# A change to a kernel

A Trainium2 kernel in raw Bass. Each change is traced through the code before it is run; then its result is given, and at the end why.

## The inputs

From the reference program:

~~~python
D_MODEL = 1024
BATCH = 1
SEQ = 256
DEPTH = 1
N_HEADS = 8
HEAD_DIM = 64
ATTN_WIDTH = N_HEADS * HEAD_DIM
CONV_WIDTH = D_MODEL // 2
CONV_KERNEL = 31
MOBA_BLOCK = 256
MOBA_TOPK = 3
Q_CHUNK = 64
D_FF = 4 * D_MODEL
EPS = 1e-6
IN_COLS = 3 * ATTN_WIDTH + 2 * CONV_WIDTH + 2 * D_MODEL
kernel_name = "hybrid_moba_conformer_conv_block"
_drawn_inputs = setup_inputs
def setup_inputs(seed: int = 0) -> dict:
    key = jax.random.key(seed)
    ks = jax.random.split(key, 20)
    n = jax.random.normal
    f = jnp.float32
    return {
        "x": n(ks[0], (BATCH, SEQ, D_MODEL), f),
        "g_mix": 1.0 + 0.02 * n(ks[1], (DEPTH, D_MODEL), f),
        "w_in": n(ks[2], (DEPTH, D_MODEL, IN_COLS), f) * D_MODEL ** -0.5,
        "b_glu": 0.02 * n(ks[3], (DEPTH, 2 * CONV_WIDTH), f),
        "w_dw": n(ks[4], (DEPTH, CONV_KERNEL, CONV_WIDTH), f) * CONV_KERNEL ** -0.5,
        "b_dw": 0.02 * n(ks[5], (DEPTH, CONV_WIDTH), f),
        "ln_g": 1.0 + 0.02 * n(ks[6], (DEPTH, CONV_WIDTH), f),
        "ln_b": 0.02 * n(ks[7], (DEPTH, CONV_WIDTH), f),
        "w_conv_pw": n(ks[8], (DEPTH, CONV_WIDTH, D_MODEL), f) * CONV_WIDTH ** -0.5,
        "b_conv_pw": 0.02 * n(ks[9], (DEPTH, D_MODEL), f),
        "w_attn_up": n(ks[10], (DEPTH, ATTN_WIDTH, D_MODEL), f) * ATTN_WIDTH ** -0.5,
        "w_out": n(ks[11], (DEPTH, D_MODEL, D_MODEL), f) * D_MODEL ** -0.5,
        "g_ffn": 1.0 + 0.02 * n(ks[12], (DEPTH, D_MODEL), f),
        "w_ff1": n(ks[13], (DEPTH, D_MODEL, D_FF), f) * D_MODEL ** -0.5,
        "w_ff2": n(ks[14], (DEPTH, D_FF, D_MODEL), f) * D_FF ** -0.5,
        "g_final": 1.0 + 0.02 * n(ks[15], (D_MODEL,), f),
    }
def setup_inputs(seed=0):
    import zlib
    import numpy as np
    out = dict(_drawn_inputs(seed))
    spreads = {}
    factors = {'g_mix': 6.01,
     'b_glu': 8.0,
     'b_dw': 12.966,
     'ln_g': 26.14,
     'ln_b': 26.5,
     'b_conv_pw': 18.977,
     'g_ffn': 8.832,
     'g_final': 8.102}
    for name, (base, spread) in spreads.items():
        noise = np.random.default_rng([zlib.crc32(name.encode()), seed]).standard_normal(out[name].shape)
        drawn = base * np.exp(spread * noise) if base else spread * noise
        out[name] = __import__('jax').numpy.asarray(drawn.astype(out[name].dtype))
    for name, factor in factors.items():
        out[name] = (out[name] * factor).astype(out[name].dtype)
    return out
~~~

## The kernel

This version passes the check below. Parts that the changes do not touch are left out, as marked.

~~~python
from contextlib import ExitStack
import concourse.bass as bass
from concourse import mybir
P = 128
T = 256
TT = T // P
D = 1024
KD = D // P
HEADS, HD = 8, 64
A = HEADS * HD
C = D // 2
CC = C // P
TAPS = 31
F = 4 * D
W = 512
HK = 4
# ... lines 17 to 19 left out
SLOTS = 4
# ... lines 21 to 25 left out
ORDER = [3, 4, 0, 1, 2, 5, 6, 7, 8]
UG, Q, K, V, GA, GC = 1, 2, 3, 4, 5, 7
U_ATTN = 2 * len(ORDER)
U_CONV = U_ATTN + 2
# ... lines 30 to 32 left out
U_LOOP = U_FF + 2
U_LAST = U_LOOP + 4 * (FB - 1)
UNITS = U_LAST + 2
assert U_LOOP % SLOTS == 0
# ... lines 37 to 54 stand in the diff
ALU = mybir.AluOpType
ACT = mybir.ActivationFunctionType
AX = mybir.AxisListType
V_BGLU, V_BDW, V_LNG, V_LNB, V_GFFN = 0, 8, 12, 16, 20
VROWS = 28
DW_ROWS = 112
def conv_share(step):
    first = sum(CONV_AT[m] for m in CONV_AT if m < step)
    return range(first, first + CONV_AT.get(step, 0))
def conv_before(m):
    tap, c = CONV[m]
    return CONV.index((tap - 1, c)) if tap > 1 else None
def build(nc, x, g_mix, w_in, b_glu, w_dw, b_dw, ln_g, ln_b, w_conv_pw, b_conv_pw,
# ... lines 68 to 75 left out
    wff2_v = w_ff2.rearrange("l (f c p) n -> (l f) p c n", p=P, c=HK)
    def unit_source(n):
        if n < U_ATTN:
            b, half = divmod(n, 2)
            rows = win_v[:, HK * half:HK * half + HK]
            return rows[:, :, ORDER[b] * W:ORDER[b] * W + W]
# ... lines 82 to 85 left out
        if n < U_FF:
            half, col = divmod(n - U_OUT, 2)
            return wout_v[:, HK * half:HK * half + HK, col * W:col * W + W]
        return wff1_v[:, HK * (n - U_FF):HK * (n - U_FF) + HK, 0:W]
    def glu_source(n, part):
        b, half = divmod(n, 2)
        col = (ORDER[0] + part) * W + b * W // 2
        return win_v[:, HK * half:HK * half + HK, col:col + W // 2]
    with ExitStack() as ctx:
        def sb(name, shape, dt=F32):
            return ctx.enter_context(nc.sbuf_tensor(name, shape, dt))
        def sem(name):
            return ctx.enter_context(nc.semaphore(name))
# ... lines 99 to 112 stand in the diff
        o_t = sb("o_t", [P, CC, T])
        PAD = TAPS - 1
        z = sb("z", [P, CC, PAD + T])
        conv = sb("conv", [P, CC, T])
        zn = sb("zn", [P, TT, C])
        gmix = sb("gmix", [P, KD])
        vec = sb("vec", [P, VROWS])
        dw = sb("dw", [P, TAPS * CC])
# ... lines 121 to 129 left out
        rstd = sb("rstd", [P, 3 + TT, TT])
# ... lines 131 to 137 left out
        psums = sb("psums", [P, PAIRS, 4])
        rinv = sb("rinv", [P, PAIRS, 4])
        root = sb("root", [P, 1])
        gmix_rows = o_t[0:KD, 2, 0:P]
# ... lines 142 to 147 stand in the diff
        ps = ctx.enter_context(nc.psum_tensor("ps", [P, 8, W], F32))
        TB, SB0 = 4, 6
        def x_chunk(k):
            bank = (4, 5, 2, 2, 3, 3, 7, 7)[k]
            return ps[:, bank, k % 2 * T:k % 2 * T + T]
        def tile_chunks(bank, t):
            return ps[:, bank + t, :].rearrange("p (c t) -> p c t", c=4)
        def o_pair():
            return ps[:, TB + 1, T:2 * T]
        def chunks(bank):
            return ps[:, bank:bank + 2, :].rearrange("p b n -> p (b n)").rearrange("p (c t) -> p c t", c=4)
        raw_full = [sem(f"raw_full{i}") for i in range(SLOTS)]
        x_full = [sem(f"x_full{t}") for t in range(TT)]
        first_parts = [sem(f"first_parts{part}") for part in range(2)]
# ... lines 162 to 183 left out
        used = sem("used")
# ... lines 185 to 188 left out
        vec_made = sem("vec_made")
# ... lines 190 to 194 left out
        rstd_made = sem("rstd_made")
        evac = sem("evac")
        gate_made = sem("gate_made")
        glu_tr = sem("glu_tr")
        glu_sig = sem("glu_sig")
# ... lines 200 to 205 stand in the diff
        zn_tr = sem("zn_tr")
        silu_sig = sem("silu_sig")
        silu_lin = sem("silu_lin")
# ... lines 209 to 217 stand in the diff
        masked = sem("masked")
        max_made = sem("max_made")
        nbias_made = sem("nbias_made")
        exp_made = sem("exp_made")
# ... lines 222 to 261 left out
        def _(sp):
            def load(n, source):
                if n >= SLOTS:
                    sp.wait_ge(lo_made, n - SLOTS + 1)
                sp.dma_start(raw[:, n % SLOTS], source).then_inc(raw_full[n % SLOTS], 16)
            def load_halves(n, rows, full):
                for part in range(2):
                    sp.dma_start(raw[:, n, rows, part * W // 2:(part + 1) * W // 2],
                                 glu_source(n, part)[:, rows]).then_inc(full, 16)
            for t in range(TT):
                sp.dma_start(res[:, t], x_v[:, t]).then_inc(x_full[t], 16)
            for part in range(2):
                sp.dma_start(raw[:, 0, 0, part * W // 2:(part + 1) * W // 2],
                             glu_source(0, part)[:, 0]).then_inc(first_parts[part], 16)
# ... lines 276 to 285 left out
            for n in range(4, U_LOOP):
                load(n, unit_source(n))
                if n == 8:
                    sp.dma_start(bias_bc[:], b_conv_pw.to_broadcast([P, D])).then_inc(bias_full, 16)
                if n == U_LOOP - 1:
                    sp.wait_ge(bias_set, 2 * TT)
                    sp.dma_start(gfin_bc[:], g_final.rearrange("(a d) -> a d", a=1).to_broadcast([P, D])).then_inc(bc_full, 16)
            with sp.Fori(0, FB - 1) as i:
                for j in range(4):
                    if j < 2:
                        source = wff1_v[:, HK * j:HK * j + HK, bass.ds(i * W + W, W)]
                    else:
                        source = wff2_v[bass.ds(i, 1), :, :, (j - 2) * W:(j - 1) * W].rearrange("f p c n -> p (f c) n")
                    sp.wait_ge(lo_made, i * 4 + (U_LOOP + j - SLOTS + 1))
# ... lines 300 to 307 left out
        def _(pool):
# ... lines 309 to 319 left out
            pool.wait_ge(const_made, 3)
            def inverse_root(k, source, count):
                pool.wait_ge(ms_made, count)
# ... lines 323 to 328 stand in the diff
        def _(act):
            act.dma_start(gmix_rows, g_mix.rearrange("l (c p) -> (l c) p", p=P)).then_inc(gmix_full, 16)
            for row, v in ((V_BGLU, b_glu), (V_BDW, b_dw), (V_LNG, ln_g), (V_LNB, ln_b), (V_GFFN, g_ffn)):
                rows = v.shape[1] // P
                act.dma_start(o_t[row:row + rows, 0, 0:P], v.rearrange("l (c p) -> (l c) p", p=P)).then_inc(vec_full, 16)
            def high(n):
                act.wait_ge(raw_full[n % SLOTS], raw_count(n))
                if n >= SLOTS:
                    act.wait_ge(used, n - SLOTS + 1)
                part = slice(0, HK) if n > 3 else slice(2, HK)
                nc.scalar.copy(w_hi[:, n % SLOTS, part], raw[:, n % SLOTS, part]).then_inc(hi_made, 1)
            act.wait_ge(zero_made, 1)
            nc.scalar.activation(first_sig[:], zero_b[:, 0:1], ACT.Sigmoid)
            def square_input(t):
                nc.scalar.activation(nat[:, t], res[:, t], ACT.Square, accum_out=sq_sum[:, 0, t:t + 1]).then_inc(sq_made, 1)
            act.wait_ge(gmix_tr, 1)
            nc.scalar.copy(gmix[:], ps[:, SB0, 0:KD]).then_inc(gmix_made, 1)
            act.wait_ge(gmix_made, 1)
            for pair in range(4):
                for k in (2 * pair, 2 * pair + 1):
                    act.wait_ge(x_tr, 1 if k == 0 else pair + 2)
                    nc.scalar.activation(a_hi[:, k], x_chunk(k), ACT.Copy, scale=gmix[:, k:k + 1]).then_inc(xt_hi, 1)
                if pair == 0:
                    act.wait_ge(first_full, 32)
                    nc.scalar.copy(w_hi[:, 0, 1], raw[:, 0, 1]).then_inc(first_hi[1], 1)
                if pair == 1:
                    high(0)
                if pair == 2:
                    act.wait_ge(second_full, 32)
                    nc.scalar.copy(w_hi[:, 1, 0:2], raw[:, 1, 0:2]).then_inc(second_hi, 1)
            high(1)
            act.wait_ge(third_full, 32)
            nc.scalar.copy(w_hi[:, 2, 0:2], raw[:, 2, 0:2]).then_inc(third_hi, 1)
# ... lines 362 to 366 left out
            act.wait_ge(fourth_full, 32)
            nc.scalar.copy(w_hi[:, 3, 0:2], raw[:, 3, 0:2]).then_inc(fourth_hi, 1)
            def queries_out():
# ... lines 370 to 387 stand in the diff
                    g, col = divmod(b - GA, 2)
                    dst, fn = gates[:, g, :, col * W:col * W + W], ACT.Sigmoid
                for t in range(TT):
# ... lines 391 to 398 stand in the diff
                    nc.scalar.activation(probs[:, 256 * h:256 * h + 256], ps[:, SB0 + h, 0:256], ACT.Exp,
                                         bias=nbias[:, p, h:h + 1], scale=q_scale[:, 1:2], accum_out=psums[:, p, h:h + 1])
                for h in range(2):
                    last = nc.scalar.activation(probs[:, 512 + 128 * h:640 + 128 * h], ps[:, SB0 + h, 256:384],
                                                ACT.Exp, bias=nbias[:, p, 2 + h:3 + h], scale=q_scale[:, 0:1],
                                                accum_out=psums[:, p, 2 + h:3 + h])
                last.then_inc(exp_made, 1)
            def normalise(p):
                act.wait_ge(rinv_made, p + 1)
                act.wait_ge(exp_made, p + 1)
                for h in range(2):
                    part = probs[:, 256 * h:256 * h + 256]
                    nc.scalar.activation(part, part, ACT.Copy, scale=rinv[:, p, h:h + 1])
                for h in range(2):
                    part = probs[:, 512 + 128 * h:640 + 128 * h]
                    last = nc.scalar.activation(part, part, ACT.Copy, scale=rinv[:, p, 2 + h:3 + h])
                last.then_inc(norm_made, 1)
            def o_out(p):
                act.wait_ge(pv_done, p + 1)
                nc.scalar.copy(o_t[:, p], o_pair()).then_inc(ot_made, 1)
            def probs_out(p):
                act.wait_ge(p_tr, p + 1)
# ... lines 421 to 426 stand in the diff
                    act.wait_ge(m_attn, 2 * col + t + 1)
                    nc.scalar.copy(ps[:, 2 * (1 - col) + t], bias_bc[:, col * W:col * W + W]).then_inc(bias_set, 1)
            for n in range(U_LOOP):
                if n == U_ATTN + 1:
                    set_bias(0)
                if n == S_VEC:
                    take(0)
                    act.wait_ge(vec_tr, 1)
                    nc.scalar.copy(vec[:], ps[:, SB0, P:P + VROWS]).then_inc(vec_made, 1)
                    act.wait_ge(dw_tr, 1)
                    nc.scalar.copy(dw[:], ps[:, SB0 + 1, P:P + TAPS * CC]).then_inc(vec_made, 1)
# ... lines 438 to 440 left out
                if n in GLU_AT:
                    act.wait_ge(vec_made, 1)
                    for c in (2 * GLU_AT[n], 2 * GLU_AT[n] + 1):
                        act.wait_ge(glu_tr, c + 1)
                        nc.scalar.activation(conv[:, c], ps[:, TB + c, T:2 * T], ACT.Sigmoid,
                                             bias=vec[:, V_BGLU + CC + c:V_BGLU + CC + c + 1]).then_inc(glu_sig, 1)
                    high(n + AHEAD)
                    act.wait_ge(vec_made, 2)
                    act.wait_ge(const_made, 4)
                    for c in (2 * GLU_AT[n], 2 * GLU_AT[n] + 1):
                        act.wait_ge(z_made, c + 1)
                        nc.scalar.activation(conv[:, c], z[:, c, 0:T], ACT.Identity, scale=dw[:, c:c + 1],
# ... lines 453 to 461 stand in the diff
                if S_ATT + 2 <= n < S_ATT + 2 + PAIRS:
                    o_out(n - S_ATT - 2)
                if S_ATT + 1 <= n <= S_ATT + PAIRS:
# ... lines 465 to 467 left out
                    normalise(n - S_ATT)
                if n == S_ATT + PAIRS - 1:
                    take(GA)
# ... lines 471 to 477 stand in the diff
                    act.wait_ge(ot_made, PAIRS)
                    nc.scalar.copy(b_hi[:, 0:CC], o_t[:]).then_inc(o_hi, 1)
                if n == S_SILU:
                    for c in range(CC):
                        act.wait_ge(zn_tr, 1)
                        nc.scalar.activation(conv[:, c], chunks(SB0)[:, c], ACT.Sigmoid, bias=vec[:, V_LNB + c:V_LNB + c + 1],
                                             scale=vec[:, V_LNG + c:V_LNG + c + 1]).then_inc(silu_sig, 1)
                    for half in range(2):
                        act.wait_ge(silu_made, half + 1)
                        pair = slice(2 * half, 2 * half + 2)
                        nc.scalar.copy(b_hi[:, CC + 2 * half:CC + 2 * half + 2], silu_x[:, pair]).then_inc(cz_hi, 1)
                if n in (U_CONV + 1, U_OUT):
                    col, bank = n - U_CONV - 1, (TB, SB0)[n - U_CONV - 1]
                    for t in range(TT):
                        act.wait_ge(m_tr, 2 * col + t + 1)
                        nc.scalar.copy(a_hi[:, 4 * col:4 * col + 4, t * P:t * P + P], tile_chunks(bank, t)).then_inc(m_hi, 1)
                if n in (U_OUT + 3, U_FF):
                    half = 0 if n == U_OUT + 3 else 1
                    act.wait_ge(h_tr, half + 1)
                    for c in range(4):
                        k = 4 * half + c
                        nc.scalar.activation(b_hi[:, k], chunks(2 - 2 * half)[:, c], ACT.Copy,
                                             scale=vec[:, V_GFFN + k:V_GFFN + k + 1]).then_inc(h_hi, 1)
                if n == U_FF:
                    for t in range(TT):
                        nc.scalar.activation(nat[:, t], res[:, t], ACT.Square,
                                             accum_out=sq_sum[:, 1, t:t + 1]).then_inc(sq_made, 1)
            def cross_out(blocks, units):
                for half in range(2):
                    if half == 0:
                        act.wait_ge(ff1_half, blocks)
                    else:
                        act.wait_ge(used, units)
                    nc.scalar.copy(hid[:, 2 * half:2 * half + 2],
                                   ps[:, TB + 2 * half:TB + 2 * half + 2, T:2 * T]).then_inc(cross_made, 1)
            def hidden_high(dst, blocks):
                act.wait_ge(square_made, blocks)
                nc.scalar.copy(dst[:, 0:4], hid_sq).then_inc(f_hi, 1)
            act.wait_ge(sq_made, 2 * TT)
            act.wait_ge(ms_made, 3)
            act.wait_ge(h_lo, KD)
            for t in range(TT):
                for col in range(2):
                    nc.scalar.activation(ps[:, 2 * t + col], res[:, t, col * W:col * W + W], ACT.Copy,
                                         scale=ms[:, 1, t:t + 1]).then_inc(sums_set, 1)
            cross_out(1, U_LOOP)
            with act.Fori(0, FB - 1) as i:
                for j in range(4):
                    slot = (j + AHEAD_LOOP) % SLOTS
                    act.wait_ge(raw_full[slot], i * 16 + raw_count(U_LOOP + j + AHEAD_LOOP))
                    act.wait_ge(used, i * 4 + (U_LOOP + j + AHEAD_LOOP - SLOTS + 1))
                    nc.scalar.copy(w_hi[:, slot], raw[:, slot]).then_inc(hi_made, 1)
                    if j == 0:
                        act.wait_ge(used, i * 4 + U_LOOP)
# ... lines 532 to 536 left out
            act.wait_ge(used, U_LAST)
            act.wait_ge(sum_made, 2 * FB)
            nc.scalar.copy(ps[:, TB, 0:T], ps[:, 3, T:W]).then_inc(last_moved, 1)
# ... lines 540 to 544 left out
            def last_root():
                act.wait_ge(sq_made, 2 * TT + 5)
                act.wait_ge(mean_part, 3)
                nc.scalar.activation(root[:], sq_sum[:, 2, 4:5], ACT.Sqrt, bias=sq_sum[:, 1, 3:4],
                                     scale=1.0 / D).then_inc(root_made, 1)
            def scaled_out(t, at):
                act.wait_ge(rstd_made, 3 + t)
                act.wait_ge(y_scaled, 2 + 3 * t)
                nc.scalar.activation(res[:, t, at:D], gates[:, 0, t, at:D], ACT.Copy,
                                     scale=rstd[:, 3 + t, 0:1]).then_inc(out_made_act, 1)
# ... lines 555 to 566 left out
        def _(dve):
# ... lines 568 to 572 left out
            def low_pair(n, pair, made):
                part = slice(2 * pair, 2 * pair + 2)
                nc.vector.tensor_tensor(w_lo[:, n, part], raw[:, n, part], w_hi[:, n, part].bitcast(F32),
                                        ALU.subtract).then_inc(made, 1)
            for part in range(2):
                cols = slice(part * W // 2, (part + 1) * W // 2)
                dve.wait_ge(first_parts[part], 16)
                nc.vector.tensor_copy(w_hi[:, 0, 0, cols], raw[:, 0, 0, cols]).then_inc(first_hi[0], 1)
# ... lines 581 to 606 left out
            nc.vector.tensor_scalar(ms[:, 0], sq_sum[:, 0, 0:TT], 1.0 / D, EPS, ALU.mult, ALU.add).then_inc(ms_made, 1)
# ... lines 608 to 611 left out
            def conv_products(step):
                for m in conv_share(step):
                    tap, c = CONV[m]
                    if tap == 1:
                        dve.wait_ge(conv_first, c + 1)
                    else:
                        dve.wait_ge(conv_step, conv_before(m) + 1)
                    w = tap * CC + c
                    nc.vector.scalar_tensor_tensor(out=conv[:, c], in0=z[:, c, tap:tap + T], scalar=dw[:, w:w + 1],
                                                   in1=conv[:, c], op0=ALU.mult, op1=ALU.add).then_inc(conv_step, 1)
            def row_max(p):
                dve.wait_ge(scored, p + 1)
                dve.wait_ge(mask_made, 1)
                diagonals = ps[:, SB0:SB0 + 2, P:3 * P]
                nc.vector.tensor_tensor(diagonals, diagonals, mask[:].rearrange("p (h s) k -> p h (s k)", h=1).to_broadcast([P, 2, 2 * P]),
                                        ALU.add).then_inc(masked, 1)
                dve.wait_ge(masked, p + 1)
                nc.vector.tensor_reduce(smax[:, p, 0:2], ps[:, SB0:SB0 + 2, 0:256], AX.X,
                                        ALU.max).then_inc(max_made, 1)
                nc.vector.tensor_reduce(smax[:, p, 2:4], ps[:, SB0:SB0 + 2, 256:384], AX.X,
# ... lines 632 to 637 stand in the diff
            def tile_products(n, t):
                if t == 0:
                    dve.wait_ge(tile_done, n - U_CONV + 1)
                else:
                    dve.wait_ge(used, n + 1)
            for n in range(U_LOOP):
                if n in GLU_AT:
                    dve.wait_ge(vec_made, 2)
                    for c in (2 * GLU_AT[n], 2 * GLU_AT[n] + 1):
                        dve.wait_ge(glu_sig, c + 1)
                        nc.vector.scalar_tensor_tensor(out=z[:, c, PAD:PAD + T], in0=ps[:, TB + c, 0:T],
                                                       scalar=vec[:, V_BGLU + c:V_BGLU + c + 1], in1=conv[:, c],
                                                       op0=ALU.add, op1=ALU.mult).then_inc(z_made, 1)
                    dve.wait_ge(z_made, 2 * GLU_AT[n] + 2)
                    dve.wait_ge(const_made, 4)
                if n == S_QSCALE:
                    dve.wait_ge(rstd_made, 1)
                    nc.vector.tensor_scalar(q_scale[:], rstd[:, 0, 0:TT], SCALE, None, ALU.mult).then_inc(q_scaled, 1)
                    for at, t in ((0, 1), (2, 0)):
                        nc.vector.tensor_scalar(q_neg[:, at:at + 2], rstd[:, 0, t:t + 1].to_broadcast([P, 2]), -SCALE, None,
                                                ALU.mult).then_inc(q_scaled, 1)
                if n == S_ATT:
# ... lines 660 to 665 stand in the diff
                        nc.vector.bn_stats(stats[:, t], ps[:, TB + t]).then_inc(ln_chain, 1)
                    dve.wait_ge(ln_chain, TT)
                    for t in range(TT):
                        last = nc.vector.bn_aggr(mean_var[:, t], stats[:, t])
                    last.then_inc(zn_made, 1)
                    dve.wait_ge(zn_made, 1)
                    nc.vector.tensor_scalar(ln_var[:], mean_var[:, :, 1], EPS, None, ALU.add).then_inc(ms_made, 1)
                    dve.wait_ge(rstd_made, 2)
                    for t in range(TT):
                        nc.vector.tensor_scalar(zn[:, t], ps[:, TB + t], mean_var[:, t, 0:1], rstd[:, 1, t:t + 1],
                                                ALU.subtract, ALU.mult).then_inc(zn_made, 1)
                if n == S_SILU:
                    dve.wait_ge(zn_tr, 1)
                    for half in range(2):
                        dve.wait_ge(silu_sig, 2 * half + 2)
                        for c in (2 * half, 2 * half + 1):
                            nc.vector.tensor_scalar(silu_x[:, c], chunks(SB0)[:, c], vec[:, V_LNG + c:V_LNG + c + 1],
                                                    vec[:, V_LNB + c:V_LNB + c + 1], ALU.mult, ALU.add).then_inc(silu_lin, 1)
                        dve.wait_ge(silu_lin, 2 * half + 2)
                        pair = slice(2 * half, 2 * half + 2)
                        nc.vector.tensor_tensor(silu_x[:, pair], silu_x[:, pair], conv[:, pair], ALU.mult).then_inc(silu_made, 1)
                    for half in range(2):
                        pair = slice(2 * half, 2 * half + 2)
                        dve.wait_ge(cz_hi, half + 1)
                        nc.vector.tensor_tensor(b_lo[:, CC + 2 * half:CC + 2 * half + 2], silu_x[:, pair],
                                                b_hi[:, CC + 2 * half:CC + 2 * half + 2].bitcast(F32),
                                                ALU.subtract).then_inc(cz_lo, 1)
# ... lines 693 to 699 stand in the diff
                                                gates[:, 0, t, col * W:col * W + W], ALU.mult).then_inc(m_attn, 1)
                if n in (U_CONV + 1, U_OUT):
                    col, bank = n - U_CONV - 1, (TB, SB0)[n - U_CONV - 1]
                    for t in range(TT):
                        dve.wait_ge(m_hi, 2 * col + t + 1)
                        tok = slice(t * P, t * P + P)
                        nc.vector.tensor_tensor(a_lo[:, 4 * col:4 * col + 4, tok], tile_chunks(bank, t),
                                                a_hi[:, 4 * col:4 * col + 4, tok].bitcast(F32),
                                                ALU.subtract).then_inc(m_lo, 1)
                if n in (U_CONV, U_CONV + 1):
                    col = n - U_CONV
                    dve.wait_ge(m_attn, 2 * col + 2)
                    for t in range(TT):
                        tile_products(n, t)
                        g = gates[:, 1, t, col * W:col * W + W]
                        nc.vector.tensor_tensor(g, ps[:, 2 * (1 - col) + t], g, ALU.mult).then_inc(m_conv, 1)
                        dve.wait_ge(m_conv, 2 * col + t + 1)
                        part = nat[:, t, col * W:col * W + W]
                        nc.vector.tensor_tensor(part, part, gates[:, 1, t, col * W:col * W + W], ALU.add).then_inc(merged, 1)
                if n in (U_OUT + 3, U_FF):
                    half = 0 if n == U_OUT + 3 else 1
                    for c in range(4):
                        k = 4 * half + c
                        dve.wait_ge(h_hi, k // 2 * 2 + 2)
                        nc.vector.scalar_tensor_tensor(out=b_lo[:, k], in0=chunks(2 - 2 * half)[:, c],
                                                       scalar=vec[:, V_GFFN + k:V_GFFN + k + 1],
                                                       in1=b_hi[:, k].bitcast(F32), op0=ALU.mult,
                                                       op1=ALU.subtract).then_inc(h_lo, 1)
                if n in (U_OUT + 2, U_OUT + 3):
                    col = n - U_OUT - 2
                    for t in range(TT):
                        tile_products(n, t)
                        part = res[:, t, col * W:col * W + W]
                        nc.vector.tensor_tensor(part, ps[:, 2 * (1 - col) + t], part, ALU.add).then_inc(res2, 1)
                if n == U_FF:
                    dve.wait_ge(sq_made, 2 * TT)
# ... lines 736 to 741 stand in the diff
                    low(n + AHEAD)
                if S_ATT <= n < S_ATT + PAIRS:
                    inverse(n - S_ATT)
                if n != S_OLO:
                    conv_products(n)
                if n == S_OLO:
                    dve.wait_ge(o_hi, 1)
                    nc.vector.tensor_tensor(b_lo[:, 0:CC], o_t[:], b_hi[:, 0:CC].bitcast(F32),
                                            ALU.subtract).then_inc(o_lo, 1)
            def hidden_sum(crosses):
                for half in range(2):
                    pair = slice(2 * half, 2 * half + 2)
                    dve.wait_ge(cross_made, crosses + (half + 1))
                    nc.vector.tensor_tensor(hid[:, pair], ps[:, TB + 2 * half:TB + 2 * half + 2, 0:T], hid[:, pair],
                                            ALU.add).then_inc(sum_made, 1)
            def hidden_square(blocks):
                dve.wait_ge(sum_made, blocks * 2)
                nc.vector.scalar_tensor_tensor(out=hid_sq, in0=hid, scalar=0.0, in1=hid, op0=ALU.max,
                                               op1=ALU.mult).then_inc(square_made, 1)
# ... lines 761 to 765 left out
            with dve.Fori(0, FB - 1) as i:
                for j in range(4):
                    slot = (j + AHEAD_LOOP) % SLOTS
                    dve.wait_ge(hi_made, i * 4 + (U_LOOP + j + AHEAD_LOOP + 1))
                    nc.vector.tensor_tensor(w_lo[:, slot], raw[:, slot], w_hi[:, slot].bitcast(F32),
                                            ALU.subtract).then_inc(lo_made, 1)
                    if j == 0:
                        hidden_low(a_hi, a_lo, i + 1)
# ... lines 774 to 780 left out
            def scale_gain(count, t, part, sums):
                dve.wait_ge(sq_made, 2 * TT + count)
                nc.vector.scalar_tensor_tensor(out=gates[:, 0, t, part], in0=sums, scalar=rsq[:, t:t + 1],
                                               in1=gfin_bc[:, part], op0=ALU.mult, op1=ALU.mult).then_inc(y_scaled, 1)
            def first_mean(count, t):
                dve.wait_ge(sq_made, 2 * TT + count)
                nc.vector.tensor_scalar(sq_sum[:, 1, 2 + t:3 + t], sq_sum[:, 2, count - 1:count], 1.0 / D, EPS,
                                        ALU.mult, ALU.add).then_inc(mean_part, 1)
# ... lines 789 to 793 left out
            def final_scale(t):
                dve.wait_ge(rstd_made, 3 + t)
                for tile, low, high in SCALED:
                    if tile == t:
                        nc.vector.tensor_scalar(res[:, t, low:high], gates[:, 0, t, low:high], rstd[:, 3 + t, 0:1], None,
                                                ALU.mult).then_inc(out_made, 1)
# ... lines 800 to 812 left out
            nc.vector.reciprocal(rstd[:, 4, 0:1], root[:]).then_inc(rstd_made, 1)
            final_scale(1)
        @block.tensor
        def _(pe):
            def transpose(dst, src):
                return nc.tensor.transpose(dst, src, ident[0:src.shape[0], 0:src.shape[0]])
            def transpose_chunks(bank, source):
                for c in range(4):
                    for t in range(TT):
                        last = transpose(chunks(bank)[:, c, t * P:t * P + P], source(t, c))
                return last
            def products(slot, k, hi, lo, bank, t, start, stop, seeded=False):
                dst = ps[:, bank]
# ... lines 826 to 832 left out
            def unit(n, hi, lo, first, bank, start, stop, between=None, place=HK - 1, tiles=False,
# ... lines 834 to 843 left out
                last.then_inc(used, 1)
# ... lines 845 to 849 left out
            transpose(ps[:, SB0, 0:KD], gmix_rows).then_inc(gmix_tr, 1)
# ... lines 851 to 858 left out
            transpose(ps[:, SB0, P:P + VROWS], vec_rows).then_inc(vec_tr, 1)
# ... lines 860 to 887 left out
            last.then_inc(used, 1)
# ... lines 889 to 895 left out
            pe.wait_ge(xt_lo, KD)
# ... lines 897 to 902 left out
            last.then_inc(used, 1)
            def scores(p):
                for s, at, keys in ((1, 0, 256), (0, 256, 128)):
                    for h in range(2):
                        rows = slice(HD * h, HD * h + HD)
                        last = nc.tensor.matmul(ps[:, SB0 + h, at:at + keys], qk_t[rows, 0, p, s * P:s * P + P],
                                                qk_t[rows, 1, p, 0:keys], start=True, stop=True)
# ... lines 910 to 921 left out
            def values(p):
                pe.wait_ge(pt_made, p + 1)
                if p:
                    pe.wait_ge(ot_made, p)
                for kb in range(2):
                    for h in range(2):
                        head = slice(HD * (2 * p + h), HD * (2 * p + h) + HD)
                        at = 3 * h * P + 2 * P * kb
                        last = nc.tensor.matmul(o_pair()[HD * h:HD * h + HD, kb * P:T], v_nat[:, kb, head],
                                                probs_t[:, at:at + T - kb * P], start=kb == 0, stop=kb == 1)
                last.then_inc(pv_done, 1)
# ... lines 933 to 987 stand in the diff
                    if n > S_ATT:
                        pe.wait_ge(exp_made, n - S_ATT)
                    scores(n - S_ATT)
                if S_ATT + 1 <= n <= S_ATT + PAIRS:
                    probs_transposed(n - S_ATT - 1)
# ... lines 993 to 999 stand in the diff
                            last = transpose(ps[:, TB + t, c * P:c * P + P], conv[:, c, t * P:t * P + P])
                    last.then_inc(conv_tr, 1)
            def zn_transposed():
                pe.wait_ge(zn_made, 1 + TT)
                transpose_chunks(SB0, lambda t, c: zn[:, t, c * P:c * P + P]).then_inc(zn_tr, 1)
            def merged_transposed(col, bank):
                for t in range(TT):
                    pe.wait_ge(merged, 2 * col + t + 1)
                    for c in range(4):
                        last = transpose(tile_chunks(bank, t)[:, c], nat[:, t, col * W + c * P:col * W + c * P + P])
                    last.then_inc(m_tr, 1)
            def res_transposed(col):
                pe.wait_ge(res2, 2 * col + 2)
                for c in range(4):
                    for t in range(TT):
                        last = nc.tensor.matmul(chunks(2 - 2 * col)[:, c, t * P:t * P + P],
                                                res[:, t, col * W + c * P:col * W + c * P + P], ident[:], is_transpose=True,
                                                start=c % 2 == 0 and t == 0, stop=c % 2 == 1 and t == 1)
# ... lines 1018 to 1024 stand in the diff
                pe.wait_ge(bias_set, 2 * col + 2)
                pe.wait_ge(cz_lo, 2)
                unit(U_CONV + col, b_hi, b_lo, CC, lambda t: 2 * (1 - col) + t, False, True,
                     (lambda: merged_transposed(0, TB)) if col == 1 else None, tiles=True, seeded=True)
            for half in range(2):
                for col in range(2):
# ... lines 1031 to 1035 left out
                    unit(U_OUT + 2 * half + col, a_hi, a_lo, HK * half, lambda t: 2 * (1 - col) + t, half == 0, half == 1,
                         ((lambda: merged_transposed(1, SB0)) if half == 0 and col == 0 else
                          (lambda: res_transposed(0)) if half == 1 and col == 1 else None),
                         place=1 if half == 1 else HK - 1, tiles=True)
            def up(slot, j, between=None, place=1, sums=None, groups=(range(4),)):
                for group in groups:
                    for c in group:
                        cols = slice(c * P, c * P + P)
                        if sums is not None and c % 2 == 0:
                            pe.wait_ge(sum_made, sums + (c // 2 + 1))
                        for k in range(HK):
                            kk = HK * j + k
                            nc.tensor.matmul(ps[:, TB + c], w_hi[:, slot, k, cols], b_both[:, kk].rearrange("p a t -> p (a t)"),
                                             start=kk == 0, stop=False)
                        if c == place and between is not None:
                            between()
                    for c in group:
                        cols = slice(c * P, c * P + P)
                        for k in range(HK):
                            kk = HK * j + k
                            last = nc.tensor.matmul(ps[:, TB + c, 0:T], w_lo[:, slot, k, cols], b_hi[:, kk],
                                                    start=False, stop=kk == KD - 1)
                        if j == 1 and c == 1:
                            last.then_inc(ff1_half, 1)
                last.then_inc(used, 1)
# ... lines 1061 to 1065 left out
            def hidden_block(i, first):
                for j in range(4):
# ... lines 1068 to 1079 left out
                    last.then_inc(used, 1)
# ... lines 1081 to 1118 left out
~~~

## The check

Each version is built for the chip and then run in the instruction-level simulator with its race detector on. The run must end, and the outputs must be finite and agree with the reference within bounds. A version can fail by a data race, a semaphore race, a deadlock, NaN or inf, wrong values, a read of memory that it has not written, or a refusal by the build. The simulator fills memory that was never written with NaN and refuses most reads of bytes that still belong to an earlier tile. The race detector takes semaphore waits and drains, with what follows from them, as order. Queue order serves between TensorE's matmuls and transposes, except in the row-tile case below; on another engine it does not order a compute instruction's write after an earlier compute instruction's read, whatever the distance. It also counts as data races, when nothing orders them, two engines on one PSUM bank and 32-partition quadrant, reads included; two matmuls from different row tiles of one tiling mode into one bank and quadrant; and two Pool instructions in which different Q7 cores both read or both write the same 16 partitions, the cores being counted from each operand's start partition. A wait on an engine's compute instruction covers its earlier compute instructions. Most reads of SBUF or PSUM bytes last written under another tensor's name are refused, padding included.

## Change 1, to the kernel above

~~~diff
--- before.py
+++ after.py
@@ -37,18 +37,23 @@
 S_VEC = 1
 GLU_AT = {2: 0, 4: 1}
 Q_BANKS = (0, 1, 4, 5)
-S_QSCALE, S_KT = 6, 8
+S_QSCALE, S_QSUM, S_KSUM = 6, 6, 8
+K_BANKS = (2, 3, 6, 7)
+S_ROW = 3
 S_ATT = 9
 PAIRS = HEADS // 2
 S_OLO = S_ATT + 6
 S_GATE = 14
+S_PART = 16
 S_LN = 16
 S_SILU = U_ATTN
 CONV = [(tap, c) for tap in range(1, 10) for c in (0, 1)]
 CONV += [(tap, c) for tap in range(1, 10) for c in (2, 3)]
-CONV += [(tap, c) for tap in range(10, TAPS) for c in range(4)]
-CONV_AT = {2: 6, 3: 12, 4: 9, 5: 9, 6: 9, 7: 7, 8: 6, 9: 5, 10: 8, 11: 11, 12: 12, 13: 11, 14: 10, 15: 5}
-assert len(CONV) == sum(CONV_AT.values()) == (TAPS - 1) * 4
+TAPS_ACT = {5: (26,), 6: (27,), 7: (28, 29), 8: (30,)}
+TAPS_DVE = TAPS - sum(len(taps) for taps in TAPS_ACT.values())
+CONV += [(tap, c) for tap in range(10, TAPS_DVE) for c in range(4)]
+CONV_AT = {2: 6, 3: 12, 4: 9, 5: 9, 6: 6, 7: 7, 8: 2, 9: 3, 10: 6, 11: 9, 12: 10, 13: 9, 14: 7, 15: 5}
+assert len(CONV) == sum(CONV_AT.values()) == (TAPS_DVE - 1) * 4
 F32 = mybir.dt.float32
 F32R = mybir.dt.float32r
 BF16 = mybir.dt.bfloat16
@@ -99,14 +104,15 @@
         raw = sb("raw", [P, SLOTS, HK, W])
         w_hi = sb("w_hi", [P, SLOTS, HK, W], F32R)
         w_lo = sb("w_lo", [P, SLOTS, HK, W], F32R)
-        a_hi = sb("a_hi", [P, KD, T], F32R)
-        a_lo = sb("a_lo", [P, KD, T], F32R)
+        a_both = sb("a_both", [P, KD, 2, T], F32R)
+        a_hi, a_lo = a_both[:, :, 0], a_both[:, :, 1]
         b_both = sb("b_both", [P, KD, 2, T], F32R)
         b_hi, b_lo = b_both[:, :, 0], b_both[:, :, 1]
         res = sb("res", [P, TT, D])
         nat = sb("nat", [P, TT, D])
         gates = sb("gates", [P, 2, TT, D])
         v_nat = sb("v_nat", [P, TT, A])
+        rstd_row = sb("rstd_row", [P, T])
         qk_t = sb("qk_t", [P, 2, CC, T])
         probs = sb("probs", [P, 768])
         probs_t = sb("probs_t", [P, 768])
@@ -142,6 +148,8 @@
         vec_rows = o_t[0:VROWS, 0, 0:P]
         dw_rows = o_t[0:TAPS * CC, 1, 0:P]
         bias_bc = gfin_bc
+        tap_out = (gates[:, 1, 0].rearrange("p (c t) -> p c t", c=CC), gates[:, 1, 1].rearrange("p (c t) -> p c t", c=CC))
+        conv_part = zn[:].rearrange("p t c -> p (t c)").rearrange("p (c t) -> p c t", c=CC)
         hid = nat[:, 0, :].rearrange("p (c t) -> p c t", c=4)
         hid_sq = nat[:, 1, :].rearrange("p (c t) -> p c t", c=4)
         silu_x = zn[:, :, :].rearrange("p t c -> p (t c)").rearrange("p (c t) -> p c t", c=CC)
@@ -200,6 +208,10 @@
         z_made = sem("z_made")
         conv_first = sem("conv_first")
         conv_step = sem("conv_step")
+        part_first = sem("part_first")
+        tap_made = sem("tap_made")
+        tap_added = sem("tap_added")
+        conv_made = sem("conv_made")
         conv_tr = sem("conv_tr")
         ln_chain = sem("ln_chain")
         zn_made = sem("zn_made")
@@ -209,9 +221,13 @@
         silu_made = sem("silu_made")
         cz_hi = sem("cz_hi")
         cz_lo = sem("cz_lo")
+        q_cross = sem("q_cross")
         q_made = sem("q_made")
         q_scaled = sem("q_scaled")
-        k_tr = sem("k_tr")
+        row_tr = sem("row_tr")
+        row_made = sem("row_made")
+        k_cross = sem("k_cross")
+        k_sum = sem("k_sum")
         k_made = sem("k_made")
         mask_made = sem("mask_made")
         scored = sem("scored")
@@ -323,6 +339,12 @@
                 n = source.shape[1]
                 nc.gpsimd.tensor_tensor(rstd[:, k, 0:n], source, half_neg[:, 0:n], ALU.pow).then_inc(rstd_made, 1)
             inverse_root(0, ms[:, 0], 1)
+            pool.wait_ge(part_first, CC)
+            for i in range(1, TAPS - TAPS_DVE):
+                pool.wait_ge(tap_made, CC * i)
+                if i > 1:
+                    pool.wait_ge(tap_added, 16 * (i - 1))
+                nc.gpsimd.dma_start(conv_part, tap_out[i % 2], accum_op=ALU.add).then_inc(tap_added, 16)
             inverse_root(1, ln_var[:], 2)
             inverse_root(3, ms[:, 2, 0:1], 4)
         @block.scalar
@@ -370,18 +392,18 @@
                 act.wait_ge(used, 2 * Q + 2)
                 for half in range(2):
                     bank = Q_BANKS[2 * half]
-                    nc.scalar.copy(qk_t[:, 0, 2 * half:2 * half + 2], ps[:, bank:bank + 2, 0:T]).then_inc(q_made, 1)
+                    nc.scalar.copy(qk_t[:, 0, 2 * half:2 * half + 2], ps[:, bank:bank + 2, T:2 * T]).then_inc(q_cross, 1)
             def take(b):
                 bank = 2 * (b % 2)
                 act.wait_ge(used, 2 * b + 2)
                 if b == 0:
                     act.wait_ge(rstd_made, 1)
-                if b == K:
-                    act.wait_ge(glu_tr, CC)
+                if b == GC:
+                    act.wait_ge(tap_added, 16 * (TAPS - TAPS_DVE - 1))
                 if b == GA:
                     dst, fn = gates[:, 0, :, 0:W], ACT.Copy
-                elif b < 2 or b == K:
-                    dst, fn = nat[:, :, (b % 2) * W:(b % 2) * W + W], ACT.Copy
+                elif b < 2:
+                    dst, fn = nat[:, :, b * W:b * W + W], ACT.Copy
                 elif b == V:
                     dst, fn = v_nat[:], ACT.Copy
                 else:
@@ -391,8 +413,10 @@
                     last = nc.scalar.activation(dst[:, t], ps[:, bank + t], fn, scale=rstd[:, 0, t:t + 1])
                 last.then_inc(evac, 1)
             def keys_out():
-                act.wait_ge(k_tr, 1)
-                nc.scalar.copy(qk_t[:, 1], chunks(SB0)).then_inc(k_made, 1)
+                act.wait_ge(used, 2 * K + 2)
+                for half in range(2):
+                    bank = K_BANKS[2 * half]
+                    nc.scalar.copy(qk_t[:, 1, 2 * half:2 * half + 2], ps[:, bank:bank + 2, T:2 * T]).then_inc(k_cross, 1)
             def exps(p):
                 act.wait_ge(nbias_made, p + 1)
                 for h in range(2):
@@ -421,6 +445,17 @@
                 if p:
                     act.wait_ge(pv_done, p)
                 nc.scalar.copy(probs_t[:], ps[:, TB:TB + 2, :].rearrange("p b n -> p (b n)")[:, 0:768]).then_inc(pt_made, 1)
+            def tap_products(step):
+                for tap in TAPS_ACT.get(step, ()):
+                    act.wait_ge(z_made, CC)
+                    i = tap - TAPS_DVE
+                    if i > 2:
+                        act.wait_ge(tap_added, 16 * (i - 2))
+                    for c in range(CC):
+                        w = tap * CC + c
+                        dst = tap_out[i % 2][:, c] if i else conv_part[:, c]
+                        nc.scalar.activation(dst, z[:, c, tap:tap + T], ACT.Copy,
+                                             scale=dw[:, w:w + 1]).then_inc(tap_made if i else part_first, 1)
             def set_bias(col):
                 act.wait_ge(bias_full, 16)
                 for t in range(TT):
@@ -453,9 +488,13 @@
                                              bias=vec[:, V_BDW + c:V_BDW + c + 1]).then_inc(conv_first, 1)
                 if n == U_CONV:
                     set_bias(1)
-                if n == S_KT:
+                tap_products(n)
+                if n == S_ROW:
+                    act.wait_ge(row_tr, 1)
+                    nc.scalar.copy(rstd_row[:], ps[:, SB0, 0:T]).then_inc(row_made, 1)
+                if n == 2 * K + 1:
                     keys_out()
-                if n == 2 * Q + 1:
+                elif n == 2 * Q + 1:
                     queries_out()
                 elif n < U_ATTN and n % 2 == 1 and 0 < n // 2 < GA:
                     take(n // 2)
@@ -471,7 +510,7 @@
                 if n < U_ATTN and n % 2 == 1 and n // 2 > GA:
                     take(n // 2)
                 if n == S_GATE:
-                    act.wait_ge(evac, GA)
+                    act.wait_ge(evac, GA - 1)
                     part = gates[:, 0, :, 0:W]
                     nc.scalar.activation(part, part, ACT.Sigmoid).then_inc(gate_made, 1)
                 if n == S_OLO:
@@ -632,6 +671,24 @@
                                         ALU.max).then_inc(max_made, 1)
                 dve.wait_ge(max_made, 2 * p + 2)
                 nc.vector.tensor_tensor(nbias[:, p], smax[:, p], q_neg[:], ALU.mult).then_inc(nbias_made, 1)
+            def queries_sum():
+                for half in range(2):
+                    bank = Q_BANKS[2 * half]
+                    dve.wait_ge(q_cross, half + 1)
+                    part = qk_t[:, 0, 2 * half:2 * half + 2]
+                    nc.vector.tensor_tensor(part, ps[:, bank:bank + 2, 0:T], part, ALU.add).then_inc(q_made, 1)
+            def keys_sum():
+                dve.wait_ge(row_made, 1)
+                row = rstd_row[:].rearrange("p (c t) -> p c t", c=1).to_broadcast([P, 2, T])
+                for half in range(2):
+                    bank = K_BANKS[2 * half]
+                    dve.wait_ge(k_cross, half + 1)
+                    part = qk_t[:, 1, 2 * half:2 * half + 2]
+                    nc.vector.tensor_tensor(part, ps[:, bank:bank + 2, 0:T], part, ALU.add).then_inc(k_sum, 1)
+                for half in range(2):
+                    dve.wait_ge(k_sum, half + 1)
+                    part = qk_t[:, 1, 2 * half:2 * half + 2]
+                    nc.vector.tensor_tensor(part, part, row, ALU.mult).then_inc(k_made, 1)
             def inverse(p):
                 dve.wait_ge(exp_made, p + 1)
                 nc.vector.reciprocal(rinv[:, p], psums[:, p]).then_inc(rinv_made, 1)
@@ -660,6 +717,10 @@
                     dve.wait_ge(q_scaled, 3)
                 if S_ATT <= n < S_ATT + PAIRS:
                     row_max(n - S_ATT)
+                if n == S_PART:
+                    dve.wait_ge(tap_added, 16 * (TAPS - TAPS_DVE - 1))
+                    dve.wait_ge(conv_step, (TAPS_DVE - 1) * CC)
+                    nc.vector.tensor_tensor(conv[:], conv[:], conv_part, ALU.add).then_inc(conv_made, 1)
                 if n == S_LN:
                     dve.wait_ge(conv_tr, 1)
                     for t in range(TT):
@@ -693,7 +754,7 @@
                 if n in (U_ATTN, U_ATTN + 1):
                     col = n - U_ATTN
                     dve.wait_ge(used, n + 1)
-                    dve.wait_ge(evac, len(ORDER) - 1)
+                    dve.wait_ge(evac, len(ORDER) - 2)
                     dve.wait_ge(gate_made, 1)
                     for t in range(TT):
                         nc.vector.tensor_tensor(nat[:, t, col * W:col * W + W], ps[:, 2 * (1 - col) + t],
@@ -736,6 +797,10 @@
                     nc.vector.tensor_scalar(ms[:, 1], sq_sum[:, 1, 0:TT], 1.0 / D, EPS, ALU.mult, ALU.add).then_inc(ms_made, 1)
                     dve.wait_ge(ms_made, 3)
                     nc.vector.reciprocal(rsq[:], ms[:, 1]).then_inc(rsq_made, 1)
+                if n == S_QSUM:
+                    queries_sum()
+                if n == S_KSUM:
+                    keys_sum()
                 if n == S_OLO:
                     conv_products(n)
                 if n and n + AHEAD < U_LOOP + AHEAD_LOOP:
@@ -933,55 +998,66 @@
             def glu_transposed(hb):
                 pe.wait_ge(vec_made, 2)
                 pe.wait_ge(evac, hb + 1)
+                if hb == 1:
+                    pe.wait_ge(row_made, 1)
                 for c in (2 * hb, 2 * hb + 1):
                     for part in range(2):
                         for t in range(TT):
                             col = hb * W + part * (W // 2) + c % 2 * P
                             last = transpose(ps[:, TB + c, part * T + t * P:part * T + t * P + P], nat[:, t, col:col + P])
                     last.then_inc(glu_tr, 1)
-            def queries(n):
+            def turned(n, banks):
                 weights(n)
                 for c in range(CC):
                     if n == 2 * Q and c == 2:
                         pe.wait_ge(z_made, 2)
+                    if n == 2 * K and c == 2:
+                        pe.wait_ge(z_made, CC)
                     cols = slice(c * P, c * P + P)
                     for k in range(HK):
                         kk = HK * (n % 2) + k
-                        dst = ps[:, Q_BANKS[c], 0:T]
-                        nc.tensor.matmul(dst, w_hi[:, n % SLOTS, k, cols], a_lo[:, kk], start=kk == 0, stop=False)
-                        nc.tensor.matmul(dst, w_hi[:, n % SLOTS, k, cols], a_hi[:, kk], start=False, stop=False)
-                        last = nc.tensor.matmul(dst, w_lo[:, n % SLOTS, k, cols], a_hi[:, kk], start=False,
-                                                stop=kk == KD - 1)
+                        nc.tensor.matmul(ps[:, banks[c]], w_hi[:, n % SLOTS, k, cols],
+                                         a_both[:, kk].rearrange("p a t -> p (a t)"), start=kk == 0, stop=False)
+                    for k in range(HK):
+                        kk = HK * (n % 2) + k
+                        last = nc.tensor.matmul(ps[:, banks[c], 0:T], w_lo[:, n % SLOTS, k, cols], a_hi[:, kk],
+                                                start=False, stop=kk == KD - 1)
                     if n == 2 * Q and c == 1:
                         glu_transposed(GLU_AT[n])
                 last.then_inc(used, 1)
             for n in range(1, U_ATTN):
                 b, half = divmod(n, 2)
-                if half == 0 and b >= 2:
-                    pe.wait_ge(evac, b - 1 if b <= V - 1 else b - 2)
+                if half == 0 and b in (Q, K):
+                    pe.wait_ge(evac, b - 1)
+                if n == 2 * GA:
+                    pe.wait_ge(k_made, 2)
+                if half == 0 and b > GA:
+                    pe.wait_ge(evac, b - 3)
                 if n == 2 * V:
                     pe.wait_ge(q_made, 2)
                 if n == 2:
                     pe.wait_ge(third_lo, 1)
                 if n == 3:
                     pe.wait_ge(fourth_lo, 1)
-                if b == Q:
-                    queries(n)
+                if b in (Q, K):
+                    turned(n, Q_BANKS if b == Q else K_BANKS)
                 elif n > 1:
                     unit(n, a_hi, a_lo, HK * half, lambda t: 2 * (b % 2) + t, half == 0, half == 1,
                          (lambda: glu_transposed(GLU_AT[n])) if n in GLU_AT else None)
                 if n == S_VEC:
                     pe.wait_ge(dw_full, 16 * 2)
                     transpose(ps[:, SB0 + 1, P:P + TAPS * CC], dw_rows).then_inc(dw_tr, 1)
-                if n == S_KT:
-                    pe.wait_ge(evac, K)
-                    pe.wait_ge(z_made, CC)
-                    transpose_chunks(SB0, lambda t, c: nat[:, t, W + c * P:W + c * P + P]).then_inc(k_tr, 1)
+                if n == S_ROW:
+                    pe.wait_ge(rstd_made, 1)
+                    pe.wait_ge(vec_made, 1)
+                    for t in range(TT):
+                        last = transpose(ps[:, SB0, t * P:t * P + P], rstd[:, 0, t:t + 1].to_broadcast([P, P]))
+                    last.then_inc(row_tr, 1)
                 if n == S_ATT:
-                    pe.wait_ge(k_made, 1)
+                    pe.wait_ge(k_made, 2)
                     pe.wait_ge(q_made, 2)
                 if n == S_ATT + 2:
-                    pe.wait_ge(evac, V)
+                    pe.wait_ge(evac, V - 1)
                 if n == S_ATT + PAIRS - 1:
                     values(n - S_ATT - 2)
                 if S_ATT <= n < S_ATT + PAIRS:
@@ -993,7 +1069,7 @@
                 if S_ATT + 2 <= n < S_ATT + 2 + PAIRS and n != S_ATT + PAIRS - 1:
                     values(n - S_ATT - 2)
                 if n == S_LN:
-                    pe.wait_ge(conv_step, (TAPS - 1) * CC)
+                    pe.wait_ge(conv_made, 1)
                     pe.wait_ge(ot_made, PAIRS)
                     for t in range(TT):
                         for c in range(CC):
@@ -1018,7 +1094,7 @@
                 last.then_inc(h_tr, 1)
             for col in range(2):
                 pe.wait_ge(o_lo, 1)
-                pe.wait_ge(evac, len(ORDER) - 2 + col)
+                pe.wait_ge(evac, len(ORDER) - 3 + col)
                 unit(U_ATTN + col, b_hi, b_lo, 0, lambda t: 2 * (1 - col) + t, True, True,
                      zn_transposed if U_ATTN + col == S_SILU else None)
             for col in range(2):
~~~

### Trace

1. The hunks in order.
- Constants: `S_QSUM=6`, `S_KSUM=8`, `K_BANKS=(2,3,6,7)`, `S_ROW=3`, `S_PART=16`, `TAPS_ACT` (taps 26 to 30), `TAPS_DVE=26`, new `CONV_AT`.
- `a_hi` and `a_lo` become views of `a_both`; new `rstd_row`; `tap_out` aliases `gates[:, 1]`, `conv_part` aliases `zn`; new semaphores.
- Pool: four accumulating DMAs into `conv_part`.
- ScalarE: `queries_out` and `keys_out` copy the `T:2*T` halves; `take(K)` goes; `tap_products`; `rstd_row` copy from bank 6; `evac` wait lowered.
- VectorE: `queries_sum`, `keys_sum`, the `conv_part` add, `evac` wait lowered.
- TensorE: `turned`, new bank waits, the `rstd` transpose into bank 6, waits on `conv_made` and lowered `evac`.

2. Counts. `CONV` has 18+18+16·4 = 100 entries. `CONV_AT` runs 6, 18, 27, 36, 42, 49, 51, 54, 60, 69, 79, 88, 95, 100, and (26−1)·4 = 100. The assert holds and `conv_step` reaches the 100 awaited at `S_PART`.

3. `evac`. The increments are now `take(0)`=1, `take(1)`=2, V=3, GA=4, b=6→5, 7→6, 8→7.
- TensorE: n=4 waits 1, n=6 waits 2 (banks 2,3 freed by `take(1)`), n=11 waits 3 (`v_nat`).
- b=6 waits 3 (banks 0,1 from V), b=7 waits 4, b=8 waits 5.
- U_ATTN waits 6 for banks 2,3 (col 0) and 7 for banks 0,1 (col 1).
- ScalarE `S_GATE` waits 4 and VectorE waits 7.
Each count names the right take.

4. Q banks 0,1,4,5. `turned` writes `ps[:, bank]` 512 wide from `a_both[:, kk]` (hi then lo), with `start` only at kk=0, and adds `w_lo·a_hi` onto `0:T`. All 512 columns are written by the first matmul, so later ones accumulate. ScalarE reads `T:2*T` after `used >= 6`. VectorE reads `0:T` after `q_cross >= half+1`, so the two engines are never on one bank together. V (n=8) rewrites banks 0,1 after `q_made >= 2`, which closes that reuse.

5. K banks 2,3,6,7. At n=6, c=2, `pe.wait_ge(z_made, CC)` frees banks 6,7 from the GLU readers of chunks 2,3; `z_made` follows `glu_sig`. `keys_out` waits `used >= 8`, and `keys_sum` waits `k_cross`, then `k_sum`, then increments `k_made` to 2. n=10 (banks 2,3) and `scores(0)` at n=9 (banks 6,7) both stand behind `k_made >= 2`. `probs_transposed` into banks 4,5 comes after `q_made >= 2` at n=9. `rstd_row` is written at ScalarE n=3 and read behind `row_made`. The K scale is per token along the free axis, matching the row.

6. The `S_ROW` transpose into bank 6, columns 0:256, at TensorE n=3. Earlier readers are the `gmix` copy and the `vec` copy, both covered by `vec_made >= 1` (and by 2 in `glu_transposed(0)`). `glu_transposed(0)` at n=2 writes banks 4,5 only. `glu_transposed(1)` at n=4 writes bank 6 after `row_made >= 1`. `rstd[:, 0]` is read behind `rstd_made >= 1`. The operand is a step-0 free dimension, `to_broadcast([P, P])`, with dim 0 stepping one partition. The Trainium skill does not say whether TensorE refuses a step of 0, so this stays an open risk of refusal.

7. Tap chain, i = tap − 26.
- n=5: i=0 writes `conv_part` (`part_first` 4).
- n=6: i=1 writes `tap_out[1]` (`tap_made` 4).
- n=7: i=2 writes `tap_out[0]` (8); i=3 waits `tap_added >= 16` and rewrites `tap_out[1]` (12).
- n=8: i=4 waits 32 and rewrites `tap_out[0]` (16).
Pool DMA i waits `tap_made >= 4i` and `tap_added >= 16(i−1)`. The Trainium skill, DMA: Bandwidth & Descriptors, asks that an accumulating DMA come from GpSimd and wait on the earlier DMA's semaphore; both hold, and only one DMA is in flight on `tap_added`. DMA 1 reads `tap_out[1]` and finishes at 16, which is the wait of i=3. DMA 2 finishes at 32, the wait of i=4. Shapes are [128, 4, 256] on both sides.

8. Reuse of the aliases. `take(GC)` writes `gates[:, 1]` after `tap_added >= 64`; b=8 follows later on ScalarE behind the same wait. `take(GA)` and b=6 write `gates[:, 0]` only. The `zn` write at `S_LN` follows `conv_tr`, which follows `conv_made`, which follows the read of `conv_part`. At n=16 VectorE runs `S_PART` before `S_LN`, and its waits (64, 100) are met by earlier steps. Pool's next `inverse_root(1)` waits `ms_made >= 2`, made later, so no cycle forms there.

9. Deadlock around n=5 to 8. Does ScalarE's `act.wait_ge(tap_added, 16)` at n=7 hold up a `high` that TensorE needs? Pool needs only `inverse_root(0)`, `part_first >= 4` from n=5 and `tap_made >= 4` from n=6, all earlier. `tap_products(5)` needs `z_made >= 4`, from VectorE n=4, after `glu_sig` at ScalarE n=4. `queries_sum` at VectorE n=6 needs ScalarE n=5, which needs `used >= 6`; unit 5 needs `low(5)` from an earlier VectorE step. `keys_sum` at n=8 needs `used >= 8` and unit 7's low part, made before VectorE n=8. `low(n + AHEAD)` at n=8 comes after `keys_sum`, and TensorE needs it no earlier than unit 9. The value of `AHEAD` is left out; the printed waits form no cycle.

10. The removed waits. `act.wait_ge(glu_tr, CC)` guarded `take(K)` writing `nat`, which is gone. The next `nat` write, at U_ATTN on VectorE, follows `used`. `keys_out` formerly covered banks 6,7 and now `k_made` does. The reads of `z` padding and `dw` in `tap_products` stand behind `const_made >= 4` and `vec_made >= 2`, waited on ScalarE at n=2.

11. The writers of `a_hi`/`a_lo` after the change of layout. Writes such as `a_hi[:, 4*col:4*col+4, t*P:t*P+P]` keep their shape on the strided view. `hidden_high` writes `dst[:, 0:4]` as [128, 4, 256]. `turned` at n=4 reads `a_lo`, ordered by `pe.wait_ge(xt_lo, KD)` earlier. Does the x transposition in bank 7 or 2,3 clash with K? Those readers finish before `xt_lo` reaches 8.

12. Space per partition in KiB: `raw`, `w_hi`, `w_lo` 96; `a_both`, `b_both` 32; `res`, `nat` 16; `gates` 16; `v_nat` 4; `qk_t` 8; `probs` pair 6; `o_t` 4; `z` 4.5; `conv` 4; `zn` 4; `rstd_row` 1; `gfin_bc` 4 by its broadcast. That is about 200, with small tensors left out, against about 208 usable; growth is 1 KiB.

13. One pair remains: the `rstd` row read on TensorE against Pool's later writes to `rstd[:, 1]`, which are different bytes. The `n=3` ScalarE order is `rstd_row` copy, then `take(1)` on banks 2,3; `row_tr` comes after unit 3 without needing `evac >= 2`, so this resolves.

14. Weighing. The counts agree, each bank reuse has its wait, and no certain fault appears. The open risks are a refusal of the step-0 TensorE operand and the handling of the accumulating SBUF-to-SBUF DMA. The riskiest new access is the rewrite of `tap_out[i % 2]` while a DMA reads it, closed by `act.wait_ge(tap_added, 16 * (i - 2))`. The forecast is a pass.

Verdict before the run: it passes the check (chance of passing: 62 in 100).

### Result

The version passed the check. It also gave the right result on a Trainium2 chip.

## Why change 1 passed

A near version failed with a data race:

~~~text
PsumBankConflict: PSUM bank conflict (core 0): PE WRITE(ps) and the earlier Activation READ(ps) both use PSUM bank 6, partitions 0-31, and nothing orders them: the earlier instruction is Activation instruction #41 and engine PE is only synchronized with Activation instructions through #40.
Prior Instruction I-297 : ACT Activation wait:S[glu_tr]>=3 out=[dt.float32@conv_set+512:[[1024, 128], [1, 256]]] in=[dt.float32@ps_set+3328:[[4096, 128], [1, 256]], dt.float32@vec_set+6:[[28, 128], [1, 1]], 1, 0] func=ActivationFunctionType.Sigmoid  update:S[glu_sig]++1
[cut]
~~~

From that version to this one:

~~~diff
--- before.py
+++ after.py
@@ -399,4 +399,6 @@
                 if b == 0:
                     act.wait_ge(rstd_made, 1)
+                if b == GC:
+                    act.wait_ge(tap_added, 16 * (TAPS - TAPS_DVE - 1))
                 if b == GA:
                     dst, fn = gates[:, 0, :, 0:W], ACT.Copy
@@ -997,4 +999,6 @@
                 pe.wait_ge(vec_made, 2)
                 pe.wait_ge(evac, hb + 1)
+                if hb == 1:
+                    pe.wait_ge(row_made, 1)
                 for c in (2 * hb, 2 * hb + 1):
                     for part in range(2):
@@ -1009,5 +1013,5 @@
                         pe.wait_ge(z_made, 2)
                     if n == 2 * K and c == 2:
-                        pe.wait_ge(row_made, 1)
+                        pe.wait_ge(z_made, CC)
                     cols = slice(c * P, c * P + P)
                     for k in range(HK):
~~~

The most exposed place is PSUM banks 6 and 7. With `K_BANKS = (2, 3, 6, 7)`, `turned` at n = 2·K = 6 writes `ps[:, banks[c]]` for c = 2 and 3 into those banks, where `glu_transposed(1)` had put GLU chunks 2 and 3 (TB + c = 6, 7). ScalarE's sigmoid reads `ps[:, TB + c, T:2 * T]` there and VectorE reads `0:T`.

The deciding rule is the check's, and the Trainium skill, PSUM — Partial Sum Buffer, states the same: two engines on one bank and quadrant need semaphore order. `pe.wait_ge(z_made, CC)` gives it. `z_made` reaches 4 only after VectorE's reads, each behind `dve.wait_ge(glu_sig, c + 1)`.

The near version waited on `row_made` there. That count comes from ScalarE's copy at n = 3, which precedes the n = 4 sigmoid, so it covers none of it. The message fits: I-297 is the Sigmoid behind `glu_tr>=3` (c = 2), at offset 3328 = 6·512 + 256, bank 6, and TensorE is synchronized only through #40, not #41. The TensorE instruction is cut; in the printed TensorE order, the first write to bank 6 after `glu_tr` reaches 3 is the first K matmul with c = 2. The `row_made` wait moved to `glu_transposed(1)`, where the `evac >= 2` wait above it already orders the write to bank 6 after the `rstd_row` copy; no run shown tests the added `act.wait_ge(tap_added, ...)` in `take(GC)`; neither orders TensorE after the sigmoid.

The trace in hindsight. Step 5 decided the case: it named `pe.wait_ge(z_made, CC)` as the line freeing banks 6 and 7, the very line the near version lacked; step 14 ranked the `tap_out` rewrite as riskier instead. Step 9 rested on the left-out `AHEAD`, `low` and `weights`, and step 12 on left-out tensors and a guessed size for `gfin_bc`. The result settles that the build accepts the step-0 operand `to_broadcast([P, P])`, the accumulating DMA from `tap_out` and the space; the run on the chip, not the simulator, shows that these gave right values there.

To carry over. When a change sends matmuls into PSUM banks that held other data, list every other engine's last access to each bank, read or write, and check that TensorE's wait counts an increment on that access, on a later compute instruction of its engine, or on an instruction behind a wait or drain that covers the access, not one from an earlier instruction of the same engine.
